# A change to a kernel

A Trainium2 kernel in raw Bass. Each change is traced through the code before it is run; then its result is given, and at the end why.

## The inputs

From the reference program:

~~~python
D_MODEL = 1024
BATCH = 1
SEQ = 256
DEPTH = 2
CTX_LEN = 256
GRID_W = 64
ROPE_BASE = 10000.0
NORM_EPS = 1e-6
LN_EPS = 1e-5
NEG_INF = -1e30
N_MOD = 9
FFN_RES = 0.5
D_FF = 2816
A_HEADS = 8
A_KV_HEADS = 2
A_HEAD_DIM = 64
A_WINDOW = 128
A_BLOCK = 128
B_CH = 512
B_KERNEL = 31
A_Q_W = A_HEADS * A_HEAD_DIM
A_KV_W = A_KV_HEADS * A_HEAD_DIM
AB_IN_W = A_Q_W + 2 * A_KV_W + 2 * B_CH
AB_OUT_W = A_Q_W + B_CH
C_HEADS = 8
C_Q_LORA = 256
C_KV_LORA = 256
C_NOPE = 128
C_ROPE = 64
C_V = 128
C_BLOCK = 128
kernel_name = "hybrid_prefix_dit_macaron_block"
_drawn_inputs = setup_inputs
def setup_inputs(seed: int = 0) -> dict:
    key = jax.random.key(seed)
    ks = jax.random.split(key, 32)
    f32 = jnp.float32
    n_even = (DEPTH + 1) // 2
    n_odd = DEPTH // 2
    def w(k, shape, fan_in, gain=1.0):
        return jax.random.normal(k, shape, f32) * (gain * fan_in ** -0.5)
    def ones_noise(k, shape):
        return 1.0 + 0.02 * jax.random.normal(k, shape, f32)
    def small(k, shape):
        return 0.02 * jax.random.normal(k, shape, f32)
    return {
        "x": jax.random.normal(ks[0], (BATCH, SEQ, D_MODEL), f32),
        "c": jax.random.normal(ks[1], (BATCH, D_MODEL), f32),
        "ctx": jax.random.normal(ks[2], (BATCH, CTX_LEN, D_MODEL), f32),
        "c_ctx": jax.random.normal(ks[3], (D_MODEL,), f32),
        "w_mod": w(ks[4], (DEPTH, D_MODEL, N_MOD * D_MODEL), D_MODEL, 0.5),
        "b_mod": small(ks[5], (DEPTH, N_MOD * D_MODEL)),
        "g_norm": ones_noise(ks[6], (DEPTH, 3, D_MODEL)),
        "ffn_w_in": w(ks[7], (DEPTH, 2, D_MODEL, 2 * D_FF), D_MODEL),
        "ffn_w_out": w(ks[8], (DEPTH, 2, D_FF, D_MODEL), D_FF),
        "ab_w_in": w(ks[9], (n_even, D_MODEL, AB_IN_W), D_MODEL),
        "a_sink": 0.5 * jax.random.normal(ks[10], (n_even, A_HEADS), f32),
        "b_w_dw": w(ks[11], (n_even, B_KERNEL, B_CH), B_KERNEL),
        "b_b_dw": small(ks[12], (n_even, B_CH)),
        "b_ln_g": ones_noise(ks[13], (n_even, B_CH)),
        "b_ln_b": small(ks[14], (n_even, B_CH)),
        "ab_w_out": w(ks[15], (n_even, AB_OUT_W, D_MODEL), AB_OUT_W),
        "c_w_dq": w(ks[16], (n_odd, D_MODEL, C_Q_LORA), D_MODEL),
        "c_g_q": ones_noise(ks[17], (n_odd, C_Q_LORA)),
        "c_w_uq": w(ks[18], (n_odd, C_Q_LORA, C_HEADS * (C_NOPE + C_ROPE)), C_Q_LORA),
        "c_w_dkv": w(ks[19], (n_odd, D_MODEL, C_KV_LORA + C_ROPE), D_MODEL),
        "c_g_kv": ones_noise(ks[20], (n_odd, C_KV_LORA)),
        "c_w_uk": w(ks[21], (n_odd, C_KV_LORA, C_HEADS * C_NOPE), C_KV_LORA),
        "c_w_uv": w(ks[22], (n_odd, C_KV_LORA, C_HEADS * C_V), C_KV_LORA),
        "c_w_o": w(ks[23], (n_odd, C_HEADS * C_V, D_MODEL), C_HEADS * C_V),
        "g_final": ones_noise(ks[24], (D_MODEL,)),
    }
def setup_inputs(seed=0):
    import zlib
    import numpy as np
    out = dict(_drawn_inputs(seed))
    spreads = {}
    factors = {'b_mod': 2.697,
     'g_norm': 8.0,
     'a_sink': 8.0,
     'b_b_dw': 28.725,
     'b_ln_g': 37.213,
     'b_ln_b': 41.964,
     'c_g_q': 8.0,
     'c_g_kv': 22.354,
     'g_final': 23.341}
    for name, (base, spread) in spreads.items():
        noise = np.random.default_rng([zlib.crc32(name.encode()), seed]).standard_normal(out[name].shape)
        drawn = base * np.exp(spread * noise) if base else spread * noise
        out[name] = __import__('jax').numpy.asarray(drawn.astype(out[name].dtype))
    for name, factor in factors.items():
        out[name] = (out[name] * factor).astype(out[name].dtype)
    return out
~~~

## The kernel

This version passes the check below. Parts that the changes do not touch are left out, as marked.

~~~python
from contextlib import ExitStack
import numpy as np
import concourse.bass as bass
from concourse import mybir
P = 128
D = 1024
DT = D // P
LAT, CTX = 256, 256
TOK = LAT + CTX
D_FF = 2816
GROUPS = (8, 8, 6)
SLAB = 2048
HALF = SLAB // 2
HEADS = 8
A_DIM, A_KV, B_CH, TAPS = 64, 2, 512, 31
CT = B_CH // P
PAD = TAPS // 2
NOPE, ROPE, C_V, LORA = 128, 64, 128, 256
N_MOD = 9
MODT = N_MOD * DT
# ... lines 21 to 23 left out
FFN_SLABS = sum(g + 4 for g in GROUPS)
W_FFN0 = 0
W_AB = W_FFN0 + FFN_SLABS
W_FFN1 = W_AB + 7 + 4
W_FFN2 = W_FFN1 + FFN_SLABS
W_MLA = W_FFN2 + FFN_SLABS
# ... lines 30 to 33 left out
FFN_OUTS = 4 * len(GROUPS)
B_FFN = (0, FFN_OUTS + 4, 2 * FFN_OUTS + 4, 3 * FFN_OUTS + 8)
B_AB = FFN_OUTS
B_MLA = 3 * FFN_OUTS + 4
# ... lines 38 to 41 left out
NORM_BASE = {}
# ... lines 43 to 58 left out
def build(nc, tokens, cond, vecs, consts, wmod, wstream, out):
# ... lines 60 to 62 left out
    with ExitStack() as ctx:
        def sb(name, shape, dt=F32, where=ctx):
            return where.enter_context(nc.sbuf_tensor(name, shape, dt))
        def sem(name):
            return ctx.enter_context(nc.semaphore(name))
        xT = sb("xT", [P, DT, TOK])
        a_hi = sb("a_hi", [P, DT, TOK], F32R)
        a_lo = sb("a_lo", [P, DT, TOK], F32R)
        h_hi = sb("h_hi", [P, 8, TOK], F32R)
        h_lo = sb("h_lo", [P, 8, TOK], F32R)
# ... lines 73 to 83 stand in the diff
        mask_r = sb("mask_r", [P, 2, P], F32R)
        vec = sb("vec", [P, N_VEC])
# ... lines 86 to 96 left out
        rinv = sb("rinv", [P, 32])
# ... lines 98 to 102 left out
        with ExitStack() as first:
            mring = sb("mring", [P, 4, D], where=first)
# ... lines 105 to 120 stand in the diff
        in_tok = sem("in_tok")
        in_cond = sem("in_cond")
# ... lines 123 to 128 left out
        slab_done = sem("slab_done")
# ... lines 130 to 157 left out
        step_done = sem("step_done")
# ... lines 159 to 161 left out
        piece_lo = sem("piece_lo")
        scores_done = sem("scores_done")
        nmax_ready = sem("nmax_ready")
        exp_done = sem("exp_done")
        sink_done = sem("sink_done")
        pt_done = sem("pt_done")
# ... lines 168 to 175 stand in the diff
        ln_mean = sem("ln_mean")
        ln_cent = sem("ln_cent")
# ... lines 178 to 182 left out
        stored = sem("stored")
# ... lines 184 to 186 left out
        def cols(hi, lo, i, a=0, b=TOK):
            return hi[:, i, a:b], lo[:, i, a:b]
        AB_PIECES = []
        for t in range(4):
# ... lines 191 to 201 stand in the diff
                n_step += 1
                MLA_SIGNAL.append((step_done, n_step))
            else:
                MLA_SIGNAL.append((slab_done, ends))
# ... lines 206 to 219 left out
        N_AB = len(AB_PIECES)
        ROPE_INDEX = {}
        CTX_INDEX = {}
        for j, p in enumerate(AB_PIECES + MLA_PIECES):
            if p[3]:
# ... lines 225 to 243 stand in the diff
            def slab(w, slot, wait=None):
                if wait is not None:
                    sp.wait_ge(lo_ready, wait)
                sp.dma_start(raw[:, slot], wstream[ds(w, 1)].rearrange("a p n -> p (a n)")) \
                  .then_inc(raw_loaded[slot], 16)
            def mod_tile(n, slot, wait=None):
                if wait is not None:
                    sp.wait_ge(mod_dots, wait)
                sp.dma_start(mring[:, slot], wmod[ds(n, 1)].rearrange("a p n -> p (a n)")) \
                  .then_inc(mod_loaded[slot], 16)
            sp.dma_start(cb[:], cond.partition_broadcast(P)).then_inc(in_cond, 16)
            for n in range(4):
                mod_tile(n, n)
            sp.dma_start(vec[:], vecs).then_inc(in_small, 16)
            sp.dma_start(xT[:], tokens).then_inc(in_tok, 16)
# ... lines 259 to 261 left out
            sp.dma_start(cst[:], consts).then_inc(in_small, 16)
# ... lines 263 to 282 left out
            def only(w0, w2, last_ffn=False):
                with sp.Fori(w0, w2 - 1, 2) as w:
                    for j in range(2):
                        if last_ffn:
                            sp.wait_ge(both_split, w + (j - 1 - W_FFN3))
# ... lines 288 to 290 left out
            assert (w1 - W_FFN3) % 2 == 0
            only(w1, W_FFN3 + 2)
# ... lines 293 to 299 stand in the diff
            pool.memset(ones[:], 1.0).then_inc(gp_const, 1)
            pool.memset(ypad[:], 0.0).then_inc(gp_const, 1)
            def split_lo(w, slot, width=SLAB):
                pool.wait_ge(hi_ready, w + 1)
                pool.tensor_tensor(w_lo[:, slot, 0:width], raw[:, slot, 0:width],
                                   w_hi[:, slot, 0:width].bitcast(F32), ALU.subtract).then_inc(lo_ready, 1)
            def add_taps(first, last):
                for n in range(first, last):
# ... lines 308 to 312 left out
                    pool.tensor_tensor(conv[:, n % 2], conv[:, n % 2], tap_slot(n), ALU.add).then_inc(tap_add, 1)
# ... lines 314 to 331 left out
        def _(act):
# ... lines 333 to 342 left out
            def norm_apply(name, tiles, emit):
                base = NORM_BASE[name]
                for k in range(tiles):
                    act.wait_ge(xn_ready, base + k + 1)
                    if k >= 2:
                        act.wait_ge(normed, base + k - 1)
                    emit(k)
# ... lines 350 to 398 left out
            def pieces(j, piece, base_wait=None):
                src, hi, _, runs, (s, value) = piece
                act.wait_ge(s, value)
                if runs:
                    r = ROPE_INDEX[j]
                    if len(runs) == 1:
                        if j >= 2:
                            act.wait_ge(piece_lo, j - 1)
                        act.activation(full[:, r % 2, LAT:TOK], src[:, LAT:TOK], ACT.Copy).then_inc(rope_ctx, 1)
                    act.wait_ge(rope_full, r + 1)
# ... lines 409 to 416 stand in the diff
                        act.wait_ge(nmax_ready, u + 1)
                        if i >= 3:
                            act.wait_ge(pt_done, u - 2)
                        for n, (_, _, c0, width) in enumerate(spans(qts)):
                            last = act.activation(probs[:, i % 3, c0:c0 + width], ps[S_BANK[i % 3]][:, c0:c0 + width],
                                                  ACT.Exp, bias=nmax[:, at + n:at + n + 1], scale=factor,
                                                  accum_out=den[:, at + n:at + n + 1])
                        last.then_inc(exp_done, 1)
                        if sink:
                            act.activation(esink[:, at:at + len(qts)], nmax[:, at:at + len(qts)], ACT.Exp,
# ... lines 427 to 443 stand in the diff
                        act.wait_ge(out_free[t], b + j + 3)
                        squares(RES[next_norm], j, t, nt)
                    act.wait_ge(slab_done, w + j + 1)
                    split_hi(w + j + 2, (w + j) % 2, w + j + 2)
# ... lines 448 to 454 left out
            act.activation(ident_r[:], ident, ACT.Copy).then_inc(act_const, 1)
            act.activation(mask_r[:], cst[:, C_MASK:C_MASK + 2 * P].rearrange("p (a n) -> p a n", a=2),
                           ACT.Copy).then_inc(act_const, 1)
# ... lines 458 to 470 left out
            for c in range(CT):
                act.wait_ge(slab_done, w + c + 1)
# ... lines 473 to 475 left out
                act.activation(sil[:, c % 2], ps[2 * (c % 2) + 1][:], ACT.Sigmoid).then_inc(glu_sig, 1)
# ... lines 477 to 484 left out
            for j in range(N_AB):
                if j in (0, 2, 4):
# ... lines 487 to 492 stand in the diff
            def ab_beside(i):
                if 25 + 2 * i < CONV_ADDS:
                    tap_products(25 + 2 * i, min(27 + 2 * i, CONV_ADDS))
                if i in (LN_UNIT + 3, LN_UNIT + 4):
                    for c in (0, 1) if i == LN_UNIT + 3 else (2, 3):
                        act.wait_ge(ln_cent, c + 1)
# ... lines 499 to 512 stand in the diff
            modulated("mla", 4, TOK)
            w = W_MLA
# ... lines 515 to 521 stand in the diff
                    act.activation(sq[:, t, 0:nt], ps[2 * i + t][:, 0:nt], ACT.Square).then_inc(stat_sq, 1)
                split_hi(w + i + 2, (w + i) % 2, w + i + 2)
            def lora_emit(g, nt, dst):
                def emit(k):
                    gcol = vec[:, g + k:g + k + 1]
                    act.activation(full[:, k % 2, 0:nt], xn[:, k % 2, 0:nt], ACT.Copy, scale=gcol)
                    act.activation(dst(k), xn[:, k % 2, 0:nt], ACT.Copy, scale=gcol).then_inc(nhi_ready, 1)
# ... lines 529 to 531 left out
            act.wait_ge(normed, NORM_BASE["ckv"] + 2)
            j = N_AB
            for i, parts in enumerate(MLA_STEPS):
                for _ in parts:
                    pieces(j, MLA_PIECES[j - N_AB])
                    j += 1
# ... lines 538 to 551 stand in the diff
            count = [0]
            def link(ins):
# ... lines 554 to 556 left out
            def mod_dot(slot, value, n):
                dve.wait_ge(mod_loaded[slot], value)
                dve.wait_ge(mod_first, n + 1)
                dve.tensor_tensor_reduce(unread[:], mring[:, slot], cb[:, 0], 1.0, 0.0,
                                         ALU.mult, ALU.add, stage[:, 0, slot:slot + 1]).then_inc(mod_first, 1)
                dve.tensor_tensor_reduce(mring[:, slot], mring[:, slot], cb[:, 1], 1.0, 0.0, ALU.mult, ALU.add,
                                         stage[:, 1, slot:slot + 1]).then_inc(mod_dots, 1)
# ... lines 564 to 567 left out
            def finalize(layer, place, parts=("shift", "scale", "gate")):
                s = 3 * layer + place
                base = layer * MODT + place * 3 * DT
# ... lines 571 to 610 left out
            def norm_apply(name, bank, tiles, nt, src, dst_hi, dst_lo):
                base = NORM_BASE[name]
                dve.wait_ge(rstd_bc, CALL[name] + 1)
                for k in range(tiles + 1):
                    if k < tiles:
                        dve.tensor_tensor(xn[:, k % 2, 0:nt], src(k), ps[bank][:, 0:nt],
                                          ALU.mult).then_inc(xn_ready, 1)
                    if k >= 1:
                        e = k - 1
                        dve.wait_ge(nhi_ready, base + e + 1)
                        dve.tensor_tensor(dst_lo(e), full[:, e % 2, 0:nt], dst_hi(e).bitcast(F32),
                                          ALU.subtract).then_inc(normed, 1)
# ... lines 623 to 645 left out
            def ffn(s, name, nt, next_norm, mods=0, n0=0, after_first=None):
# ... lines 647 to 650 left out
                for g, size in enumerate(GROUPS):
                    with dve.Fori(0, size - 1, 2) as i:
                        for j in range(2):
                            slot = (f + j) % 2
# ... lines 655 to 662 left out
                            hi = h_hi[:, ds(i + j, 1), 0:nt].rearrange("p a n -> p (a n)").bitcast(F32)
                            lo = h_lo[:, ds(i + j, 1), 0:nt].rearrange("p a n -> p (a n)")
# ... lines 665 to 711 left out
            def pieces(j, piece):
# ... lines 713 to 728 left out
                dve.tensor_tensor(lo, whole, hi.bitcast(F32), ALU.subtract).then_inc(piece_lo, 1)
            def conv_taps(first, last):
                for tap in range(first, last):
                    for c in (2, 3):
# ... lines 733 to 735 left out
                        if tap == 0:
                            ins = dve.tensor_scalar(acc, x, col, vec[:, V_BDW + c:V_BDW + c + 1],
                                                    ALU.mult, ALU.add)
                        else:
                            dve.wait_ge(conv_op, 2 * tap + c - 3)
# ... lines 741 to 748 stand in the diff
                        dve.wait_ge(scores_done, u0 + i + 1)
                        link(dve.tensor_reduce(smax[:, b], ps[S_BANK[i % 3]][:].rearrange("p (b n) -> p b n", b=len(qts)),
                                               AX.X, ALU.max))
                        if sink:
                            ins = dve.tensor_scalar(nmax[:, b], smax[:, b], -factor, nsink[:, h:h + 1],
                                                    ALU.mult, ALU.min)
# ... lines 755 to 769 stand in the diff
                        if sink:
# ... lines 771 to 786 stand in the diff
                    out_tiles(s, b, w, j, nt)
                    if w + j + 2 >= W_FFN3:
                        split_lo2(w + j + 2, (w + j) % 2)
                    add_square(RES[next_norm], j, 0, nt)
                    add_square(RES[next_norm], j, 1, nt)
            dve.memset(rt[:], 0.0).then_inc(out_free[0], 2)
            dve.memset(mtmp[:], 0.0).then_inc(out_free[1], 2)
            dve.memset(rinv[:], 0.0).then_inc(pair_free, 2)
# ... lines 795 to 827 left out
            def ab_beside(i):
                if i < 5:
                    conv_taps(21 + 2 * i, 23 + 2 * i)
                if i == LN_UNIT:
# ... lines 832 to 835 left out
                    dve.tensor_tensor(ss[:, 0], ss[:, 0], ss[:, 1], ALU.add).then_inc(ln_sum, 1)
                if i in (LN_UNIT + 2, LN_UNIT + 3):
                    dve.wait_ge(ln_mean, 1)
                    for c in (0, 1) if i == LN_UNIT + 2 else (2, 3):
                        dve.scalar_tensor_tensor(out=conv[:, c], in0=ps[LN_BANK][:], scalar=-1.0 / B_CH,
                                                 in1=conv[:, c], op0=ALU.mult, op1=ALU.add).then_inc(ln_cent, 1)
                if i == LN_UNIT + 4:
                    dve.wait_ge(stat_sq, 2)
                    dve.tensor_tensor(ss[:, 0], sq[:, 0], sq[:, 1], ALU.add).then_inc(stat_add, 1)
                if i == LN_UNIT + 5:
                    dve.wait_ge(stat_sq, 4)
                    link(dve.tensor_tensor(ss[:, 1], sq[:, 0], sq[:, 1], ALU.add))
                    dve.wait_ge(stat_add, 1)
# ... lines 849 to 858 stand in the diff
            dve.wait_ge(mod_cols, n0)
# ... lines 860 to 863 left out
            for i, nt in ((0, LAT), (1, TOK)):
                dve.wait_ge(stat_sq, CT + 2 * i + 2)
# ... lines 866 to 882 stand in the diff
            dve.wait_ge(rstd_bc, CALL["final"] + 1)
            for k in range(DT):
                if k >= 2:
                    dve.wait_ge(y_ready, k - 1)
                dve.tensor_tensor(xn[:, k % 2, 0:LAT], xT[:, k, 0:LAT], ps[NORM_BANK][:, 0:LAT],
                                  ALU.mult).then_inc(xn_ready, 1)
        @block.tensor
        def _(pe):
            def passes(dst, lhs_hi, lhs_lo, rhs_hi, rhs_lo, start, stop):
                pe.matmul(dst, lhs_lo, rhs_hi, start=start, stop=False, skip_group_check=True)
                pe.matmul(dst, lhs_hi, rhs_lo, start=False, stop=False, skip_group_check=True)
                return pe.matmul(dst, lhs_hi, rhs_hi, start=False, stop=stop, skip_group_check=True)
            def weights(slot, c0, n=P):
                return w_hi[:, slot, c0:c0 + n], w_lo[:, slot, c0:c0 + n]
# ... lines 897 to 920 left out
            def out_slab(b, slot, j, kt, hi, lo, nt, w, i=None, waits=None):
# ... lines 922 to 925 left out
                for t in range(2):
# ... lines 927 to 933 left out
                    last.then_inc(slab_done if t else tile0_done, 1)
            def ffn(s, name, nt):
                residual_norm(name, nt)
                w, f, b = FFN_W[s], s * FFN_STEPS, B_FFN[s]
                for g, size in enumerate(GROUPS):
                    with pe.Fori(0, size - 1, 2) as i:
                        for j in range(2):
# ... lines 941 to 945 left out
                            two_tiles((w + j) % 2, (2 * p, 2 * p + 1), nt,
                                      name if g == 0 and j == 0 else None).then_inc(slab_done, 1)
# ... lines 948 to 951 left out
                    with pe.Fori(0, 3, 2) as i:
# ... lines 953 to 960 stand in the diff
                        if i >= 3:
                            pe.wait_ge(exp_done, u0 + i - 2)
                        for qt, key0, c0, width in spans(qts):
                            parts = chunks(h, qt, key0)
                            for n, part in enumerate(parts):
                                last = passes(bank[:, c0:c0 + width], *part, n == 0, n == len(parts) - 1)
                            if mask and qt < 2:
                                m0 = P * (1 - qt)
                                last = pe.matmul(bank[:, m0:m0 + P], ident_r[:], mask_r[:, qt],
                                                 start=False, stop=True, skip_group_check=True)
# ... lines 971 to 1007 stand in the diff
            residual_norm("ab", TOK)
            w = W_AB
            for c in range(6):
# ... lines 1011 to 1013 left out
                two_tiles((w + c) % 2, (2 * (c % 2), 2 * (c % 2) + 1), TOK,
                          "ab" if c == 0 else None).then_inc(slab_done, 1)
            pe.wait_ge(lo_ready, w + 7)
            pe.wait_ge(piece_lo, 2)
            slot = (w + 6) % 2
# ... lines 1019 to 1038 stand in the diff
                    pe.matmul(ps[LN_BANK][:], ones[:], ss[:, 0], start=True, stop=True).then_inc(ln_mean, 1)
# ... lines 1040 to 1055 stand in the diff
            ffn(1, "ffn1", TOK)
            ffn(2, "ffn2", TOK)
# ... lines 1058 to 1060 left out
            two_tiles(w % 2, (0, 1), LAT, "mla").then_inc(slab_done, 1)
            pe.wait_ge(lo_ready, w + 2)
            two_tiles((w + 1) % 2, (2, 3), TOK).then_inc(slab_done, 1)
# ... lines 1064 to 1066 left out
            slot = (w + 2) % 2
            for k in range(DT):
                last = passes(ps[0][:], *weights(slot, k * P), a_hi[:, k], a_lo[:, k], k == 0, k == DT - 1)
            last.then_inc(step_done, 1)
# ... lines 1071 to 1102 left out
            def values(i):
                def emit():
                    kt = i - 8
# ... lines 1106 to 1117 left out
            pe.wait_ge(piece_lo, N_AB + len(MLA_PIECES))
            def mla_chunks(h, qt, k0):
# ... lines 1120 to 1122 left out
                rn, rc = 4 + tile // 2, (tile % 2) * LAT + qt * P
                return [(q_hi[:, n, c:c + P], q_lo[:, n, c:c + P], a_hi[:, h], a_lo[:, h]),
                        (q_hi[r, rn, rc:rc + P], q_lo[r, rn, rc:rc + P], q_hi[r, 6], q_lo[r, 6])]
# ... lines 1126 to 1135 stand in the diff
    k, m = w.shape
    return w.reshape(rows, P, m // width, width).transpose(2, 1, 0, 3)
def _ffn_slabs(w_in, w_out):
# ... lines 1139 to 1141 left out
    slabs, at = [], 0
# ... lines 1143 to 1150 left out
def _pairs(w, rows):
    t = _tiles(w, rows, P)
    return t.reshape(t.shape[0] // 2, 2, P, rows * P).transpose(0, 2, 1, 3).reshape(-1, P, 2 * rows * P)
# ... lines 1154 to 1159 stand in the diff
    uq = c_w_uq.reshape(LORA, HEADS, NOPE + ROPE)
    uq = np.concatenate([uq[:, :, :NOPE].reshape(LORA, -1), uq[:, :, NOPE:].reshape(LORA, -1)], axis=1)
    uq = _tiles(uq, 2, P).transpose(1, 0, 2, 3).reshape(P, 3 * HALF)
# ... lines 1163 to 1172 left out
    return np.concatenate(slabs, axis=0)
# ... lines 1174 to 1188 left out
    return np.ascontiguousarray(c, dtype=np.float32)
# ... lines 1190 to 1194 left out
     ab_w_out, c_w_dq, c_g_q, c_w_uq, c_w_dkv, c_g_kv, c_w_uk, c_w_uv, c_w_o, g_final) = (
        np.asarray(a) for a in (x, c, ctx, c_ctx, w_mod, b_mod, g_norm, ffn_w_in, ffn_w_out, ab_w_in, a_sink, b_w_dw,
                                b_b_dw, b_ln_g, b_ln_b, ab_w_out, c_w_dq, c_g_q, c_w_uq, c_w_dkv, c_g_kv, c_w_uk,
                                c_w_uv, c_w_o, g_final))
# ... lines 1199 to 1220 left out
~~~

## The check

Each version is built for the chip and then run in the instruction-level simulator with its race detector on. The run must end, and the outputs must be finite and agree with the reference within bounds. A version can fail by a data race, a semaphore race, a deadlock, NaN or inf, wrong values, a read of memory that it has not written, or a refusal by the build. The simulator fills memory that was never written with NaN and refuses most reads of bytes that still belong to an earlier tile.

## Change 1, to the kernel above

~~~diff
--- before.py
+++ after.py
@@ -73,11 +73,15 @@
         raw = sb("raw", [P, 2, SLAB])
         w_hi = sb("w_hi", [P, 2, SLAB], F32R)
         w_lo = sb("w_lo", [P, 2, SLAB], F32R)
-        o_tok = sb("o_tok", [P, 2048])
+        spare = sb("spare", [P, 2048])
         work = sb("work", [P, 4, TOK])
-        sq = sb("sq", [P, 2, TOK])
-        ss = sb("ss", [P, 2, TOK])
+        with ExitStack() as norms:
+            sq = sb("sq", [P, 2, TOK], where=norms)
+            ss = sb("ss", [P, 2, TOK], where=norms)
+        pt_hi1 = sb("pt_hi1", [P, 2, TOK], F32R)
+        pt_lo1 = sb("pt_lo1", [P, 2, TOK], F32R)
         diag = sb("diag", [P, 4, P])
+        rdiag = sb("rdiag", [P, 2, 2, P])
         ones = sb("ones", [P, P])
         cst = sb("cst", [P, N_CONST])
         ident_r = sb("ident_r", [P, P], F32R)
@@ -105,16 +109,18 @@
             cb = sb("cb", [P, 2, D], where=first)
             unread = sb("unread", [P, D], mybir.dt.bfloat16, where=first)
             ypad = sb("ypad", [P, CT, 2, LAT + 2 * PAD], where=first)
-            conv = sb("conv", [P, CT, TOK], where=first)
         q_hi = sb("q_hi", [P, 7, TOK], F32R)
         q_lo = sb("q_lo", [P, 7, TOK], F32R)
         l_hi = sb("l_hi", [P, 3, TOK], F32R)
         l_lo = sb("l_lo", [P, 3, TOK], F32R)
+        conv = spare[:].rearrange("p (c n) -> p c n", c=CT)
         ident = cst[:, C_ID:C_ID + P]
         cos, sin = cst[:, C_COS:C_COS + LAT], cst[:, C_SIN:C_SIN + LAT]
         xn, full = work[:, 0:2], work[:, 2:4]
         sil, prod = work[:, 0:2], work[:, 2:4]
         probs = work[:, 0:3]
+        AB_PT = [(x[:, 4:6], x[:, 6:8]) for x in (a_hi, a_lo)]
+        MLA_PT = [(l_hi[:, 0:2], pt_hi1[:]), (l_lo[:, 0:2], pt_lo1[:])]
         ps = [ctx.enter_context(nc.psum_tensor(f"ps{i}", [P, 512], F32)) for i in range(8)]
         OUTB = 4
         S_BANK, PT_BANK, O_BANK, LN_BANK, NORM_BANK = (1, 4, 5), (6, 7), (0, 3), 2, 6
@@ -168,8 +174,8 @@
         pt_hi = sem("pt_hi")
         pt_lo = sem("pt_lo")
         pv_done = sem("pv_done")
-        o_done = sem("o_done")
-        ot_done = sem("ot_done")
+        rdiag_ready = sem("rdiag_ready")
+        v_copy = sem("v_copy")
         ot_hi = sem("ot_hi")
         ot_lo = sem("ot_lo")
         ln_sum = sem("ln_sum")
@@ -191,11 +197,11 @@
             AB_PIECES.append((ps[t % 2 + 2 * (t // 2 % 2)], *cols(h_hi, h_lo, t), ((0, LAT),),
                               (slab_done, W_AB + 5 + t // 2)))
         AB_PIECES.append((ps[0], *cols(h_hi, h_lo, 4), ((0, LAT),), (step_done, 1)))
-        AB_PIECES.append((ps[1], *cols(h_hi, h_lo, 5), (), (slab_done, W_AB + 7)))
+        AB_PIECES.append((ps[2], *cols(h_hi, h_lo, 5), (), (step_done, 2)))
         MLA_STEPS = [[("kr", 0)], [("q", 0), ("q", 1)], [("q", 2), ("q", 3)], [("q", 4), ("q", 5)]]
         MLA_STEPS += [[("kn", 2 * i), ("kn", 2 * i + 1)] for i in range(4)]
         MLA_STEPS += [[("v", 2 * i), ("v", 2 * i + 1)] for i in range(4)]
-        MLA_SIGNAL, n_step = [], 1
+        MLA_SIGNAL, n_step = [], 2
         for i in range(len(MLA_STEPS)):
             ends = {1: W_MLA + 3, 3: W_MLA + 4, 7: W_MLA + 5, 11: W_MLA + 6}.get(i)
             if ends is None:
@@ -225,19 +231,33 @@
                 ROPE_INDEX[j] = len(ROPE_INDEX)
                 if len(p[3]) == 1:
                     CTX_INDEX[j] = len(CTX_INDEX)
-        def units(blocks):
+        def units(order):
             found, at = [], 0
-            for h in range(HEADS):
-                for qts in blocks:
-                    found.append((h, qts, at))
-                    at += len(qts)
+            for h, qts in order:
+                found.append((h, qts, at))
+                at += len(qts)
             return found
-        AB_UNITS = units([((0, 0),), ((1, 0),), ((2, LAT), (3, LAT))])
-        MLA_UNITS = units([((0, 0),), ((1, 0),)])
+        LATE = HEADS // 2
+        AB_UNITS = units([(h, qts) for t in range(LATE) for qts in (((0, 0),), ((1, 0),), ((2, LAT), (3, LAT)))
+                          for h in (t, t + LATE)])
+        MLA_UNITS = units([(h, ((qt, 0),)) for h in range(HEADS) for qt in range(2)])
+        AB_PAIRS = len(AB_UNITS) // 2
         LN_UNIT = 17
         def spans(qts):
             n = TOK // len(qts)
             return [(qt, key0, i * n, n) for i, (qt, key0) in enumerate(qts)]
+        def pt_unit(buf, e, qts):
+            pair = buf[e // 2 % 2].rearrange("p a n -> p (a n)")
+            return pair.rearrange("p (k u n) -> p k u n", u=2, n=len(qts) * P)[:, :, e % 2]
+        def pt_bank(e, qts):
+            return ps[PT_BANK[e % 2]][:].rearrange("p (k n) -> p k n", n=len(qts) * P)
+        def ab_out(buf, p):
+            c, which = p // 3, p % 3
+            n = P if which < 2 else 2 * P
+            return [(slice(A_DIM * u, A_DIM * (u + 1)), slice(u * n, (u + 1) * n),
+                     buf[A_DIM * u:A_DIM * (u + 1), c, which * P:which * P + n]) for u in range(2)]
+        def mla_out(buf, p):
+            return [(slice(0, P), slice(0, LAT), buf[:, p, 0:LAT])]
         block = ctx.enter_context(nc.Block())
         @block.sync
         def _(sp):
@@ -293,7 +313,7 @@
             only(W_FFN3 + 2, N_SLABS, True)
             for k in range(DT):
                 sp.wait_ge(y_ready, k + 1)
-                sp.dma_start(out[:, k], o_tok[:, k * LAT:(k + 1) * LAT]).then_inc(stored, 16)
+                sp.dma_start(out[:, k], spare[:, k * LAT:(k + 1) * LAT]).then_inc(stored, 16)
             sp.wait_ge(stored, 16 * DT)
         @block.gpsimd
         def _(pool):
@@ -409,8 +429,8 @@
                     act.activation(hi, full[:, r % 2], ACT.Copy).then_inc(piece_hi, 1)
                 else:
                     act.activation(hi, src[:], ACT.Copy).then_inc(piece_hi, 1)
-            def attention(units, u0, sink, factor, pt_dst, beside=None):
-                for i in range(len(units) + 2):
+            def attention(units, u0, sink, factor, pt_hi_buf, out_to, beside=None):
+                for i in range(len(units) + 6):
                     if i < len(units):
                         h, qts, at = units[i]
                         u = u0 + i
@@ -427,17 +447,19 @@
                                            bias=vec[:, V_SINK + h:V_SINK + h + 1]).then_inc(sink_done, 1)
                     if beside is not None and i < len(units):
                         beside(i)
-                    if i >= 2:
+                    if 2 <= i < len(units) + 2:
                         e = i - 2
-                        u = u0 + e
-                        act.wait_ge(pt_done, u + 1)
-                        if e >= 2:
-                            act.wait_ge(pv_done, u - 1)
-                        act.activation(pt_dst[:, e % 2], ps[PT_BANK[e % 2]][:], ACT.Copy).then_inc(pt_hi, 1)
-            def turned(tiles, base, nt):
-                for c in range(tiles):
-                    act.wait_ge(ot_done, base + c + 1)
-                    act.activation(a_hi[:, c, 0:nt], ps[PT_BANK[c % 2]][:, 0:nt], ACT.Copy).then_inc(ot_hi, 1)
+                        act.wait_ge(pt_done, u0 + e + 1)
+                        if e >= 4:
+                            act.wait_ge(pv_done, u0 // 2 + e // 2 - 1)
+                        act.activation(pt_unit(pt_hi_buf, e, units[e][1]), pt_bank(e, units[e][1]),
+                                       ACT.Copy).then_inc(pt_hi, 1)
+                    if i >= 7 and i % 2:
+                        p = (i - 7) // 2
+                        act.wait_ge(pv_done, u0 // 2 + p + 1)
+                        for rows, c, dst in out_to(a_hi, p):
+                            last = act.activation(dst, ps[O_BANK[p % 2]][rows, c], ACT.Copy)
+                        last.then_inc(ot_hi, 1)
             def mixer_out(w, b, nt, next_norm):
                 for j in range(4):
                     for t in range(2):
@@ -487,6 +509,10 @@
                     x = w + 4 + j // 2
                     act.wait_ge(slab_done, x + 1)
                     split_hi(x + 2, x % 2, x + 2)
+                if j == N_AB - 1:
+                    act.wait_ge(slab_done, w + 7)
+                    act.wait_ge(piece_lo, 4)
+                    act.activation(full[:, 1], ps[1][:], ACT.Copy).then_inc(v_copy, 1)
                 pieces(j, AB_PIECES[j])
                 if j in (1, 3, 5):
                     tap_products(10 + 5 * (j // 2), 15 + 5 * (j // 2))
@@ -499,14 +525,13 @@
                         if c >= 2:
                             act.wait_ge(stat_add, 1)
                         act.activation(sq[:, c % 2], conv[:, c], ACT.Square).then_inc(stat_sq, 1)
-            attention(AB_UNITS, 0, True, A_DIM ** -0.5, h_hi[:, 6:8], ab_beside)
+            attention(AB_UNITS, 0, True, A_DIM ** -0.5, AB_PT[0], ab_out, ab_beside)
             def ln_emit(k):
                 for dst in (full[:, k % 2], a_hi[:, 4 + k]):
                     last = act.activation(dst, xn[:, k % 2], ACT.Silu, bias=vec[:, V_LNB + k:V_LNB + k + 1],
                                           scale=vec[:, V_LNG + k:V_LNG + k + 1])
                 last.then_inc(nhi_ready, 1)
             norm_apply("ln", CT, ln_emit)
-            turned(4, 0, TOK)
             mixer_out(W_AB + 7, B_AB, TOK, "ffn1")
             ffn(1, "ffn1", TOK, "ffn2")
             ffn(2, "ffn2", TOK, "mla")
@@ -515,7 +540,7 @@
             for i, nt in ((0, LAT), (1, TOK)):
                 act.wait_ge(slab_done, w + i + 1)
                 for t in range(2):
-                    dst = o_tok[:, t * LAT:(t + 1) * LAT] if i == 0 else o_tok[:, (1 + t) * TOK:(2 + t) * TOK]
+                    dst = spare[:, t * LAT:(t + 1) * LAT] if i == 0 else spare[:, (1 + t) * TOK:(2 + t) * TOK]
                     act.activation(dst, ps[2 * i + t][:, 0:nt], ACT.Copy).then_inc(lat_copy, 1)
                     if i:
                         act.wait_ge(stat_ready, 1)
@@ -538,14 +563,13 @@
                 if MLA_SIGNAL[i][0] is slab_done:
                     x = MLA_SIGNAL[i][1] - 1
                     split_hi(x + 2, x % 2, x + 2)
-            attention(MLA_UNITS, len(AB_UNITS), False, (NOPE + ROPE) ** -0.5, l_hi[:, 0:2])
-            turned(DT, 4, LAT)
+            attention(MLA_UNITS, len(AB_UNITS), False, (NOPE + ROPE) ** -0.5, MLA_PT[0], mla_out)
             mixer_out(W_MLA + 6, B_MLA, LAT, "ffn3")
             ffn(3, "ffn3", LAT, "final")
             base = NORM_BASE["final"]
             for k in range(DT):
                 act.wait_ge(xn_ready, base + k + 1)
-                act.activation(o_tok[:, k * LAT:(k + 1) * LAT], xn[:, k % 2, 0:LAT], ACT.Copy,
+                act.activation(spare[:, k * LAT:(k + 1) * LAT], xn[:, k % 2, 0:LAT], ACT.Copy,
                                scale=vec[:, V_GF + k:V_GF + k + 1]).then_inc(y_ready, 1)
         @block.vector
         def _(dve):
@@ -741,8 +765,8 @@
                             ins = dve.scalar_tensor_tensor(out=acc, in0=x, scalar=col, in1=acc,
                                                            op0=ALU.mult, op1=ALU.add)
                         ins.then_inc(conv_op, 1)
-            def attention(units, u0, sink, factor, pt_hi_buf, pt_lo_buf, o_slice, dv, beside=None):
-                for i in range(len(units) + 3):
+            def attention(units, u0, sink, factor, pt_hi_buf, pt_lo_buf, out_to, beside=None):
+                for i in range(len(units) + 6):
                     if i < len(units):
                         h, qts, at = units[i]
                         b = slice(at, at + len(qts))
@@ -755,15 +779,8 @@
                         else:
                             ins = dve.tensor_scalar(nmax[:, b], smax[:, b], -factor, None, ALU.mult)
                         ins.then_inc(nmax_ready, 1)
-                    if beside is not None and i < len(units):
-                        beside(i)
-                    if 2 <= i < len(units) + 2:
-                        e = i - 2
-                        dve.wait_ge(pt_hi, u0 + e + 1)
-                        dve.tensor_tensor(pt_lo_buf[:, e % 2], ps[PT_BANK[e % 2]][:],
-                                          pt_hi_buf[:, e % 2].bitcast(F32), ALU.subtract).then_inc(pt_lo, 1)
-                    if i >= 3:
-                        e = i - 3
+                    if 1 <= i < len(units) + 1:
+                        e = i - 1
                         h, qts, at = units[e]
                         b = slice(at, at + len(qts))
                         dve.wait_ge(exp_done, u0 + e + 1)
@@ -771,16 +788,26 @@
                             dve.wait_ge(sink_done, u0 + e + 1)
                             link(dve.tensor_tensor(den[:, b], den[:, b], esink[:, b], ALU.add))
                         link(dve.reciprocal(rinv[:, b], den[:, b]))
-                        dve.wait_ge(pv_done, u0 + e + 1)
-                        for n, (qt, _) in enumerate(qts):
-                            last = dve.tensor_scalar(o_slice(h, qt), ps[O_BANK[e % 2]][:, n * dv:(n + 1) * dv],
-                                                     rinv[:, at + n:at + n + 1], None, ALU.mult)
-                        last.then_inc(o_done, 1)
-            def turned(tiles, base, nt):
-                for c in range(tiles):
-                    dve.wait_ge(ot_hi, base + c + 1)
-                    dve.tensor_tensor(a_lo[:, c, 0:nt], ps[PT_BANK[c % 2]][:, 0:nt],
-                                      a_hi[:, c, 0:nt].bitcast(F32), ALU.subtract).then_inc(ot_lo, 1)
+                        if e >= 2:
+                            dve.wait_ge(pt_done, u0 + e - 1)
+                        for n in range(len(qts)):
+                            last = dve.tensor_scalar(rdiag[:, e % 2, n], ident, rinv[:, at + n:at + n + 1], None,
+                                                     ALU.mult)
+                        last.then_inc(rdiag_ready, 1)
+                    if beside is not None and i < len(units):
+                        beside(i)
+                    if 3 <= i < len(units) + 3:
+                        e = i - 3
+                        qts = units[e][1]
+                        dve.wait_ge(pt_hi, u0 + e + 1)
+                        dve.tensor_tensor(pt_unit(pt_lo_buf, e, qts), pt_bank(e, qts),
+                                          pt_unit(pt_hi_buf, e, qts).bitcast(F32), ALU.subtract).then_inc(pt_lo, 1)
+                    if i >= 7 and i % 2:
+                        p = (i - 7) // 2
+                        dve.wait_ge(ot_hi, u0 // 2 + p + 1)
+                        for (rows, c, lo), (_, _, hi) in zip(out_to(a_lo, p), out_to(a_hi, p)):
+                            last = dve.tensor_tensor(lo, ps[O_BANK[p % 2]][rows, c], hi.bitcast(F32), ALU.subtract)
+                        last.then_inc(ot_lo, 1)
             def mixer_out(s, w, b, nt, next_norm):
                 zero_sum(RES[next_norm])
                 for j in range(4):
@@ -849,10 +876,8 @@
                     dve.tensor_tensor(ss[:, 0], ss[:, 0], ss[:, 1], ALU.add).then_inc(stat_add, 1)
                 if i == LN_UNIT + 6:
                     rsqrt("ln", LN_BANK, TOK, 1.0 / B_CH, LN_EPS)
-            attention(AB_UNITS, 0, True, A_DIM ** -0.5, h_hi[:, 6:8], h_lo[:, 6:8],
-                      lambda h, qt: o_tok[:, qt * 512 + h * A_DIM:qt * 512 + (h + 1) * A_DIM], A_DIM, ab_beside)
+            attention(AB_UNITS, 0, True, A_DIM ** -0.5, *AB_PT, ab_out, ab_beside)
             norm_apply("ln", LN_BANK, CT, TOK, lambda k: conv[:, k], lambda k: a_hi[:, 4 + k], lambda k: a_lo[:, 4 + k])
-            turned(4, 0, TOK)
             mixer_out(1, W_AB + 7, B_AB, TOK, "ffn1")
             n0 = ffn(1, "ffn1", TOK, "ffn2", 5, n0)
             assert n0 == 2 * MODT
@@ -866,17 +891,15 @@
                 dve.tensor_tensor(ss[:, i, 0:nt], sq[:, 0, 0:nt], sq[:, 1, 0:nt], ALU.add).then_inc(stat_ready, 1)
             rsqrt("cq", NORM_BANK, LAT, 1.0 / LORA, NORM_EPS)
             dve.wait_ge(lat_copy, 2)
-            norm_apply("cq", NORM_BANK, 2, LAT, lambda k: o_tok[:, k * LAT:(k + 1) * LAT],
+            norm_apply("cq", NORM_BANK, 2, LAT, lambda k: spare[:, k * LAT:(k + 1) * LAT],
                        lambda k: l_hi[:, 0, k * LAT:(k + 1) * LAT], lambda k: l_lo[:, 0, k * LAT:(k + 1) * LAT])
             rsqrt("ckv", NORM_BANK + 1, TOK, 1.0 / LORA, NORM_EPS)
             dve.wait_ge(lat_copy, 4)
-            norm_apply("ckv", NORM_BANK + 1, 2, TOK, lambda k: o_tok[:, (1 + k) * TOK:(2 + k) * TOK],
+            norm_apply("ckv", NORM_BANK + 1, 2, TOK, lambda k: spare[:, (1 + k) * TOK:(2 + k) * TOK],
                        lambda k: l_hi[:, 1 + k], lambda k: l_lo[:, 1 + k])
             for j in range(len(MLA_PIECES)):
                 pieces(N_AB + j, MLA_PIECES[j])
-            attention(MLA_UNITS, len(AB_UNITS), False, (NOPE + ROPE) ** -0.5, l_hi[:, 0:2], l_lo[:, 0:2],
-                      lambda h, qt: o_tok[:, qt * 1024 + h * C_V:qt * 1024 + (h + 1) * C_V], C_V)
-            turned(DT, 4, LAT)
+            attention(MLA_UNITS, len(AB_UNITS), False, (NOPE + ROPE) ** -0.5, *MLA_PT, mla_out)
             mixer_out(4, W_MLA + 6, B_MLA, LAT, "ffn3")
             ffn(3, "ffn3", LAT, "final")
             rsqrt("final", NORM_BANK, LAT, 1.0 / D, NORM_EPS)
@@ -953,8 +976,8 @@
                         for j in range(2):
                             out_slab(b, (w + j) % 2, j, size, h_hi, h_lo, nt, w, i, hidden if j == 0 else None)
                     w, b = w + 4, b + 4
-            def attention(units, u0, chunks, mask, v, pt_buf, dv, beside=None):
-                for i in range(len(units) + 3):
+            def attention(units, u0, chunks, mask, v, pt_buf, beside=None):
+                for i in range(len(units) + 5):
                     if i < len(units):
                         h, qts, _ = units[i]
                         bank = ps[S_BANK[i % 3]]
@@ -971,37 +994,34 @@
                         last.then_inc(scores_done, 1)
                     if beside is not None and i < len(units):
                         beside(i)
+                    if i >= 5 and i % 2:
+                        p = (i - 5) // 2
+                        h, qts, _ = units[2 * p]
+                        n = len(qts) * P
+                        pe.wait_ge(pt_lo, u0 + 2 * p + 2)
+                        if p >= 2:
+                            pe.wait_ge(ot_lo, u0 // 2 + p - 1)
+                        tiles = TOK // n
+                        for k in range(tiles):
+                            at = [x[p % 2].rearrange("p a n -> p (a n)")[:, 2 * k * n:2 * (k + 1) * n]
+                                  for x in pt_buf]
+                            last = passes(ps[O_BANK[p % 2]][:, 0:2 * n], *v(h, qts[0][1] // P + k), *at,
+                                          k == 0, k == tiles - 1)
+                        last.then_inc(pv_done, 1)
                     if 2 <= i < len(units) + 2:
                         e = i - 2
-                        pe.wait_ge(exp_done, u0 + e + 1)
+                        qts = units[e][1]
+                        pe.wait_ge(rdiag_ready, u0 + e + 1)
                         if e >= 2:
                             pe.wait_ge(pt_lo, u0 + e - 1)
-                        for n in range(4):
-                            last = pe.transpose(ps[PT_BANK[e % 2]][:, n * P:(n + 1) * P],
-                                                probs[:, e % 3, n * P:(n + 1) * P], ident)
+                        for _, _, c0, width in spans(qts):
+                            b = c0 // width
+                            for k in range(width // P):
+                                c = (k * len(qts) + b) * P
+                                last = pe.matmul(ps[PT_BANK[e % 2]][:, c:c + P],
+                                                 probs[:, e % 3, c0 + k * P:c0 + (k + 1) * P], rdiag[:, e % 2, b],
+                                                 start=True, stop=True)
                         last.then_inc(pt_done, 1)
-                    if i >= 3:
-                        e = i - 3
-                        h, qts, _ = units[e]
-                        pe.wait_ge(pt_lo, u0 + e + 1)
-                        if e >= 2:
-                            pe.wait_ge(o_done, u0 + e - 1)
-                        for b, (qt, key0, c0, width) in enumerate(spans(qts)):
-                            tiles = width // P
-                            for n in range(tiles):
-                                c = c0 + n * P
-                                last = passes(ps[O_BANK[e % 2]][:, b * dv:(b + 1) * dv],
-                                              *[x[:, e % 2, c:c + P] for x in pt_buf],
-                                              *v(h, key0 // P + n), n == 0, n == tiles - 1)
-                        last.then_inc(pv_done, 1)
-            def turn(tiles, base, qts, stride):
-                for c in range(tiles):
-                    if c >= 2:
-                        pe.wait_ge(ot_lo, base + c - 1)
-                    for qt in range(qts):
-                        last = pe.transpose(ps[PT_BANK[c % 2]][:, qt * P:(qt + 1) * P],
-                                            o_tok[:, qt * stride + c * P:qt * stride + (c + 1) * P], ident)
-                    last.then_inc(ot_done, 1)
             pe.wait_ge(gp_const, 1)
             pe.wait_ge(act_const, 2)
             ffn(0, "ffn0", TOK)
@@ -1019,20 +1039,20 @@
             for k in range(DT):
                 last = passes(ps[0][:], *weights(slot, k * P), a_hi[:, k], a_lo[:, k], k == 0, k == DT - 1)
             last.then_inc(step_done, 1)
+            for k in range(DT):
+                last = passes(ps[1][:], *weights(slot, HALF + k * P), a_hi[:, k], a_lo[:, k], k == 0, k == DT - 1)
+            last.then_inc(slab_done, 1)
+            pe.wait_ge(v_copy, 1)
             for kt in range(4):
-                for k in range(DT):
-                    last = passes(ps[1][:, kt * P:(kt + 1) * P], a_hi[:, k, kt * P:(kt + 1) * P],
-                                  a_lo[:, k, kt * P:(kt + 1) * P], *weights(slot, HALF + k * P),
-                                  k == 0, k == DT - 1)
-            last.then_inc(slab_done, 1)
+                last = pe.transpose(ps[2][:, kt * P:(kt + 1) * P], full[:, 1, kt * P:(kt + 1) * P], ident)
+            last.then_inc(step_done, 1)
             pe.wait_ge(piece_lo, N_AB)
             def ab_chunks(h, qt, k0):
                 r = slice(A_DIM * (h // 4), A_DIM * (h // 4 + 1))
                 q = [x[r, h % 4, qt * P:(qt + 1) * P] for x in (h_hi, h_lo)]
                 return [(*q, h_hi[r, 4, k0:TOK], h_lo[r, 4, k0:TOK])]
             def ab_v(h, kt):
-                c = kt * P + (h // 4) * A_DIM
-                return h_hi[:, 5, c:c + A_DIM], h_lo[:, 5, c:c + A_DIM]
+                return h_hi[:, 5, kt * P:(kt + 1) * P], h_lo[:, 5, kt * P:(kt + 1) * P]
             def ab_beside(i):
                 if i == LN_UNIT + 1:
                     pe.wait_ge(ln_sum, 1)
@@ -1040,16 +1060,14 @@
                 if i == LN_UNIT + 6:
                     pe.wait_ge(stat_add, 2)
                     token_colsum(LN_BANK, ss[:, 0], TOK)
-            attention(AB_UNITS, 0, ab_chunks, True, ab_v, (h_hi[:, 6:8], h_lo[:, 6:8]), A_DIM, ab_beside)
+            attention(AB_UNITS, 0, ab_chunks, True, ab_v, AB_PT, ab_beside)
             token_spread("ln", LN_BANK, TOK)
-            pe.wait_ge(o_done, len(AB_UNITS))
-            turn(4, 0, 4, 512)
             def mixer_out(b, w, nt, inputs):
                 for j in range(4):
                     out_slab(b, (w + j) % 2, j, DT, a_hi, a_lo, nt, w, None, inputs if j == 0 else None)
             def ab_inputs(k):
                 if k < 4:
-                    pe.wait_ge(ot_lo, k + 1)
+                    pe.wait_ge(ot_lo, 3 * (k + 1))
                 else:
                     pe.wait_ge(normed, NORM_BASE["ln"] + k - 3)
             mixer_out(B_AB, W_AB + 7, TOK, ab_inputs)
@@ -1126,10 +1144,8 @@
             def mla_v(h, kt):
                 n, c = 2 * kt + h // 4, (h % 4) * C_V
                 return h_hi[:, n, c:c + C_V], h_lo[:, n, c:c + C_V]
-            attention(MLA_UNITS, len(AB_UNITS), mla_chunks, False, mla_v, (l_hi[:, 0:2], l_lo[:, 0:2]), C_V)
-            pe.wait_ge(o_done, len(AB_UNITS) + len(MLA_UNITS))
-            turn(DT, 4, 2, 1024)
-            mixer_out(B_MLA, W_MLA + 6, LAT, lambda k: pe.wait_ge(ot_lo, 4 + k + 1))
+            attention(MLA_UNITS, len(AB_UNITS), mla_chunks, False, mla_v, MLA_PT)
+            mixer_out(B_MLA, W_MLA + 6, LAT, lambda k: pe.wait_ge(ot_lo, AB_PAIRS + k + 1))
             ffn(3, "ffn3", LAT)
             residual_norm("final", LAT)
 def _tiles(w, rows, width):
@@ -1154,6 +1170,8 @@
 def _stream(ffn_w_in, ffn_w_out, ab_w_in, ab_w_out, c_w_dq, c_w_uq, c_w_dkv, c_w_uk, c_w_uv, c_w_o):
     aq, akv = HEADS * A_DIM, A_KV * A_DIM
     wq = ab_w_in[:, :aq].reshape(D, 2, 4, A_DIM).transpose(0, 2, 1, 3).reshape(D, aq)
+    ab_w_out = np.concatenate([ab_w_out[:aq].reshape(2, 4, A_DIM, D).transpose(1, 0, 2, 3).reshape(aq, D),
+                               ab_w_out[aq:]], axis=0)
     wa, wg = ab_w_in[:, aq + 2 * akv:aq + 2 * akv + B_CH], ab_w_in[:, aq + 2 * akv + B_CH:]
     wconv = np.concatenate([wa.reshape(D, CT, 1, P), wg.reshape(D, CT, 1, P)], axis=2).reshape(D, 2 * B_CH)
     wab = np.concatenate([wconv, wq, ab_w_in[:, aq:aq + 2 * akv]], axis=1)
~~~

### Trace

1. The hunks in order.
 - Allocation: `o_tok` becomes `spare`; `sq`, `ss` move into a stack `norms`; `pt_hi1`, `pt_lo1`, `rdiag` are new.
 - `conv` becomes a view of `spare`; `AB_PT` and `MLA_PT` name the transposed-probability buffers.
 - `o_done`, `ot_done` go; `rdiag_ready`, `v_copy` come.
 - Piece 5 reads `ps[2]` on `step_done` 2; `n_step` starts at 2.
 - Unit order pairs heads t and t+4 (AB), and both query tiles of a head (MLA); `pt_unit`, `pt_bank`, `ab_out`, `mla_out` are new.
 - ACT, DVE and PE attention are rewritten; `turned` and `turn` go.
 - PE computes V transposed in `ps[1]`, then turns it into `ps[2]`.
 - `ab_inputs`, the MLA inputs and `ab_w_out` rows are adapted.

2. Space. `rdiag` is 2·2·128·4 = 2048 bytes. `first` was 16384+8192+2048+9152+8192 = 43968 and is now 35776, but the q and l buffers laid over it take 2·14336+2·6144 = 40960. The peak there falls by 3008. `pt_hi1`, `pt_lo1` are 4096 each, the sizes of `sq` and `ss`, whose bytes were released. Net change is −960 bytes, with room.

3. Do `pt_hi1`/`pt_lo1` collide with `sq`/`ss`? Only `MLA_PT` uses them. AB's layer norm uses `sq`, `ss` beside AB attention, where the buffers are `a_hi[:, 4:8]` and `a_lo[:, 4:8]`. In MLA the latents' sums are consumed for `rsqrt`, which precedes the pieces and hence attention. Afterwards ACT's `squares` and DVE's `zero_sum` come after `pv_done` for the last pair (DVE through `ot_hi`), so PE has finished reading. Closed for the norms' uses.

4. `conv` in `spare`: its last reader is DVE's "ln" `norm_apply`. The next writers are the MLA latent copies, two FFNs later. Attention no longer writes this buffer, so it does not clash with `conv` there. The location of `tap_slot` is left out.

5. V path. PE waits `piece_lo` 2, so `ps[0]` and `ps[1]` are free. K goes to `ps[0]`, `step_done` 1; V^T (weights stationary, 512 tokens moving) to `ps[1]`, `slab_done` w+7. ACT at j = 5 waits `slab_done` w+7 and `piece_lo` 4, then copies to `full[:, 1]`. That slot's last user is rope piece 3 (r = 3), whose subtract raises `piece_lo` to 4; piece 4 uses `full[:, 0]`. The same wait frees `ps[2]` (piece 2). PE waits `v_copy` and transposes four blocks into `ps[2]`, giving token rows by V columns, the layout `ab_v` slices. `step_done` reaches 2; piece 5 waits for 2; MLA's first step then expects 3. Could ACT at j = 4 stall this? Its `split_hi` wait on w+7 needs only PE's matmuls, which need `piece_lo` 2. No cycle.

6. Unit arithmetic. AB: 24 units, columns `at` up to 32, pairs p = 3t+which. `pt_unit` splits 1024 columns as (k u n): n = 128, k = 4, or n = 256, k = 2. PE reads `2*k*n:2*(k+1)*n`, both units of one key tile. PT bank block (k·len+b)·P matches `pt_bank`. `probs` as lhsT against diagonal `rdiag` gives key rows, query columns, scaled by 1/den of the query: correct softmax. Operands are fp32 in SBUF and the output is PSUM, legal. Each 128-column block is a complete start/stop matmul, so the bank-wide bit clearing by later blocks harms nothing: the Trainium skill's PSUM page says that clearing touches bits, not data.

7. Outputs. The AB product is 128 V columns by 2n ≤ 512, one bank. Unit u uses rows 64u to 64u+63 and columns u·n onward, and kv head h//4 is 0 for t, 1 for t+4. `a_hi` channel c then holds heads t and t+4; `ab_w_out` reshaped (2,4,64) and transposed (1,0) has that row order. MLA: pair p is head p, 256 columns into `a_hi[:, p, 0:LAT]`. Those bytes hold K of head p: are they still needed? Scores of units 2p, 2p+1 precede PV p on PE, matmuls complete in order, and ACT waits `pv_done`; later scores read h > p. Closed.

8. Slot reuse. S bank: PE waits `exp_done` of unit i−3. PT bank: `pt_lo` u0+e−1, unit e−2. `probs`: ACT waits `pt_done` u−2, unit i−3. `rdiag[e % 2]`: DVE waits `pt_done` u0+e−1, unit e−2. PT buffer at e = 4: ACT waits `pv_done` 1, pair 0. O bank at p = 2: PE waits `ot_lo` 1, pair 0. PE's dropped `exp_done` wait is covered, since `rdiag_ready` follows DVE's own wait on it. PV p waits `pt_lo` 2p+2, which follows both `pt_hi`.

9. Deadlock. At iteration i, PE needs `pt_lo` i−3 (DVE trip i−1), `rdiag_ready` i−1 (DVE trip i−1) and `ot_lo` p−1 (DVE trip i−2). DVE trip i−1 needs `exp_done` i−1 (ACT trip i−2), `pt_done` i−3 (PE trip i−2) and `pt_hi` i−3 (ACT trip i−2). ACT trip i needs `nmax_ready` early in DVE trip i and `pt_done` i−1 in PE trip i. DVE's output stage in trip i needs ACT trip i, whose output stage needs PE trip i−2. Every chain descends.

10. The layer-norm hooks are the tight spot. ACT trip 21 waits `stat_add` 1, given in DVE `beside(21)`, while DVE's output stage in trip 21 waits ACT trip 21's `ot_hi` 8. DVE calls `beside` before that stage, so the increment is out first. DVE trip 22 waits `stat_sq` 4 from ACT trip 21; PE trip 23 waits `stat_add` 2 from DVE trip 22. DVE trip 17's tap waits are left out, but ACT reaches its trip 17 hook with `nmax_ready` 18, already issued.

11. Ends. AB: PE i = 27 runs p = 11; ACT and DVE i = 29 run p = 11. MLA: PE i = 19, ACT and DVE i = 21, p = 7. `ot_lo` totals 12 then 20; `ab_inputs` waits 3(k+1) and MLA 12+k+1, which match.

12. After attention, "ln" writes `a_hi[:, 4+k]` and `a_lo[:, 4+k]`, which held PT tiles. ACT and DVE have passed the last `pv_done` (DVE via `ot_hi`), so PE's reads are over; `xn` over `probs` is covered the same way. Mixer banks 4 and up are free, because PE waited for every `rdiag_ready` and `pt_lo`. ACT's and DVE's split output operands share start partitions 0 or 64.

13. Weighing: no fault followed from the printed lines. The riskiest new access is PT tiles sharing `a_hi`/`a_lo` and `sq`/`ss`; `act.wait_ge(pv_done, u0 // 2 + p + 1)` closes it, and `beside` placed before the output stage keeps the engines moving. The forecast is that the version will pass; the remaining doubt lies in unprinted tap and norm helpers.

Verdict before the run: it passes the check (chance of passing: 84 in 100).

### Result

The version passed the check.

## Why change 1 passed

A near version was refused by the build:

~~~text
AssertionError: ran out of SBUF while allocating tensor conv (dt.float32[128, 4, 512]); need 8192B, have 6912B (base=222432, top=229344)
  line 1233, in kernel: build(nc, *args, out)
  line 109, in build: conv = sb("conv", [P, CT, TOK], where=first)
  line 65, in sb: return where.enter_context(nc.sbuf_tensor(name, shape, dt))
~~~

From that version to this one (the hunks that bear on the fault; 6 others are left out):

~~~diff
--- before.py
+++ after.py
@@ -74,8 +74,11 @@
         w_hi = sb("w_hi", [P, 2, SLAB], F32R)
         w_lo = sb("w_lo", [P, 2, SLAB], F32R)
-        o_tok = sb("o_tok", [P, 2048])
+        spare = sb("spare", [P, 2048])
         work = sb("work", [P, 4, TOK])
-        sq = sb("sq", [P, 2, TOK])
-        ss = sb("ss", [P, 2, TOK])
+        with ExitStack() as norms:
+            sq = sb("sq", [P, 2, TOK], where=norms)
+            ss = sb("ss", [P, 2, TOK], where=norms)
+        pt_hi1 = sb("pt_hi1", [P, 2, TOK], F32R)
+        pt_lo1 = sb("pt_lo1", [P, 2, TOK], F32R)
         diag = sb("diag", [P, 4, P])
         rdiag = sb("rdiag", [P, 2, 2, P])
@@ -107,9 +110,9 @@
             unread = sb("unread", [P, D], mybir.dt.bfloat16, where=first)
             ypad = sb("ypad", [P, CT, 2, LAT + 2 * PAD], where=first)
-            conv = sb("conv", [P, CT, TOK], where=first)
         q_hi = sb("q_hi", [P, 7, TOK], F32R)
         q_lo = sb("q_lo", [P, 7, TOK], F32R)
-        l_hi = sb("l_hi", [P, 4, TOK], F32R)
-        l_lo = sb("l_lo", [P, 4, TOK], F32R)
+        l_hi = sb("l_hi", [P, 3, TOK], F32R)
+        l_lo = sb("l_lo", [P, 3, TOK], F32R)
+        conv = spare[:].rearrange("p (c n) -> p c n", c=CT)
         ident = cst[:, C_ID:C_ID + P]
         cos, sin = cst[:, C_COS:C_COS + LAT], cst[:, C_SIN:C_SIN + LAT]
@@ -117,6 +120,6 @@
         sil, prod = work[:, 0:2], work[:, 2:4]
         probs = work[:, 0:3]
-        AB_PT = [x[:, 4:8].rearrange("p (s a) n -> p s a n", s=2) for x in (a_hi, a_lo)]
-        MLA_PT = [x[:].rearrange("p (s a) n -> p s a n", s=2) for x in (l_hi, l_lo)]
+        AB_PT = [(x[:, 4:6], x[:, 6:8]) for x in (a_hi, a_lo)]
+        MLA_PT = [(l_hi[:, 0:2], pt_hi1[:]), (l_lo[:, 0:2], pt_lo1[:])]
         ps = [ctx.enter_context(nc.psum_tensor(f"ps{i}", [P, 512], F32)) for i in range(8)]
         OUTB = 4
~~~

The tightest place is SBUF. The rule comes from the message: everything allocated must end at or below `top=229344`. In the near version `conv` starts at 222432 and needs 8192 bytes, so it would end at 230624, which is 1280 too far.

That base already holds `mring`, `cb`, `unread` and `ypad`, 35776 bytes, so the overlaid region starts at 186656. The line that keeps this version right is `conv = spare[:].rearrange(...)`, which needs no bytes of its own. `spare` is idle then because attention no longer stages its output there.

The q and l buffers now set the peak: 40960 bytes, ending at 227616 with 1728 free. The near version's four-tile `l_hi` and `l_lo` would end at 231712, also over (arithmetic, not run). So the second MLA buffer became `pt_hi1` and `pt_lo1`, laid over the released `sq` and `ss`, 4096 bytes each.

That overlay holds in time. AB attention, which runs the layer norm beside it, uses `AB_PT`. In MLA the norms are consumed before attention, and the later `squares` follow `act.wait_ge(pv_done, u0 // 2 + p + 1)` for the last pair. DVE follows through `ot_hi`.

On a chip. No chip run of this version is shown, and a pass in the simulator leaves that open.

The trace in hindsight. The forecast was right. Step 2 decided the space: its 43968, 35776, 40960, 3008 and −960 all recount, and the near version's message fixes the room at 1728 bytes. Step 3 covers the norms' uses of `sq` and `ss` in that overlay.

The slot waits of step 8, the trip offsets of step 9 and the ends of step 11 (p = 11 and p = 7, `ot_lo` 12 then 20) recount as well.

Step 4 left `tap_slot` open, and step 10 left DVE's tap waits open, both on left-out lines. The pass settles those doubts for the simulator only.

To carry over. When a change adds buffers to a nearly full SBUF, sum each overlaid region in bytes at its own peak. Then, for every buffer moved onto released or idle bytes, find the wait that puts the last access of the old contents before the first write of the new.
